# A change to a kernel

A Trainium2 kernel in raw Bass. Each change is traced through the code before it is run; then its result is given, and at the end why.

## The inputs

From the reference program:

~~~python
D_MODEL = 1024
BATCH = 1
SEQ = 1024
DEPTH = 2
N_A = DEPTH // 2
N_B = DEPTH - N_A
RET_HEADS = 4
RET_QK_DIM = D_MODEL // RET_HEADS
RET_V_DIM = 2 * D_MODEL // RET_HEADS
RET_CHUNK = 128
ROPE_BASE = 10000.0
RET_IN_WIDTH = 2 * RET_HEADS * RET_QK_DIM + 2 * RET_HEADS * RET_V_DIM
FOX_HEADS = 16
FOX_HEAD_DIM = D_MODEL // FOX_HEADS
Q_BLOCK = 128
FORGET_BIAS_CENTER = 2.0
D_FF = 4 * D_MODEL
EPS = 1e-6
MAX_POS_OFFSET = 4096
kernel_name = "yoco_retention_forgetting_attention_adaln"
_drawn_inputs = setup_inputs
def setup_inputs(seed: int = 0) -> dict:
    key = jax.random.key(seed)
    ks = jax.random.split(key, 24)
    f32 = jnp.float32
    D = D_MODEL
    def w(k, shape, fan_in, s=1.0):
        return jax.random.normal(k, shape, f32) * (s * fan_in ** -0.5)
    def gain(k, shape):
        return 1.0 + 0.02 * jax.random.normal(k, shape, f32)
    x = jax.random.normal(ks[0], (BATCH, SEQ, D), f32)
    c = jax.random.normal(ks[1], (BATCH, D), f32)
    offset = jax.random.randint(ks[2], (BATCH, 1), 0, MAX_POS_OFFSET, dtype=jnp.int32)
    positions = offset + jnp.arange(SEQ, dtype=jnp.int32)[None, :]
    return {
        "x": x,
        "c": c,
        "positions": positions,
        "norm_mix_gain": gain(ks[3], (DEPTH, D)),
        "norm_mlp_gain": gain(ks[4], (DEPTH, D)),
        "w_ada": w(ks[5], (DEPTH, D, 6 * D), D, 0.5),
        "b_ada": 0.02 * jax.random.normal(ks[6], (DEPTH, 6 * D), f32),
        "w_mlp_in": w(ks[7], (DEPTH, D, D_FF), D),
        "w_mlp_out": w(ks[8], (DEPTH, D_FF, D), D_FF),
        "ret_w_in": w(ks[9], (N_A, D, RET_IN_WIDTH), D),
        "ret_norm_gain": gain(ks[10], (N_A, RET_HEADS, RET_V_DIM)),
        "ret_w_out": w(ks[11], (N_A, RET_HEADS * RET_V_DIM, D), RET_HEADS * RET_V_DIM),
        "kv_norm_gain": gain(ks[12], (D,)),
        "kv_w_ada": w(ks[13], (D, 2 * D), D, 0.5),
        "kv_b_ada": 0.02 * jax.random.normal(ks[14], (2 * D,), f32),
        "kv_w": w(ks[15], (D, 2 * D + FOX_HEADS), D),
        "forget_bias": FORGET_BIAS_CENTER + 0.1 * jax.random.normal(ks[16], (FOX_HEADS,), f32),
        "k_norm_gain": gain(ks[17], (FOX_HEAD_DIM,)),
        "fox_w_in": w(ks[18], (N_B, D, 2 * D), D),
        "q_norm_gain": gain(ks[19], (N_B, FOX_HEAD_DIM)),
        "fox_w_out": w(ks[20], (N_B, D, D), D),
    }
def setup_inputs(seed=0):
    import zlib
    import numpy as np
    out = dict(_drawn_inputs(seed))
    spreads = {}
    factors = {'norm_mix_gain': 7.494,
     'norm_mlp_gain': 4.746,
     'ret_norm_gain': 8.0,
     'kv_norm_gain': 31.413,
     'kv_b_ada': 8.0,
     'forget_bias': 8.0,
     'k_norm_gain': 32.922,
     'q_norm_gain': 32.906}
    for name, (base, spread) in spreads.items():
        noise = np.random.default_rng([zlib.crc32(name.encode()), seed]).standard_normal(out[name].shape)
        drawn = base * np.exp(spread * noise) if base else spread * noise
        out[name] = __import__('jax').numpy.asarray(drawn.astype(out[name].dtype))
    for name, factor in factors.items():
        out[name] = (out[name] * factor).astype(out[name].dtype)
    return out
~~~

## The kernel

This version passes the check below. Parts that the changes do not touch are left out, as marked.

~~~python
from contextlib import ExitStack
import numpy as np
import concourse.bass as bass
from concourse import mybir
ALU = mybir.AluOpType
ACT = mybir.ActivationFunctionType
AX = mybir.AxisListType
F32 = mybir.dt.float32
F32R = mybir.dt.float32r
BF16 = mybir.dt.bfloat16
I32 = mybir.dt.int32
P = 128
D = 1024
S = 1024
KT = D // P
HALF = 512
# ... lines 17 to 24 left out
W_QK, W_V = 0, 8
W_RET = 16
W_MLP0 = 24
W_FK, W_FV = 28, 32
W_FQ, W_OG = 36, 40
W_FOX = 44
W_MLP1 = 48
A_QK, A_V, A_MLP0 = 8, 24, 56
A_FK, A_FF, A_FV, A_FQ, A_OG, A_MLP1, A_OUT = 60, 68, 69, 85, 93, 101, 105
# ... lines 34 to 36 left out
Z_RET, Z_MLP0, Z_FOX, Z_MLP1 = 0, 32, 36, 52
ZR_MLP1 = 36
# ... lines 39 to 44 stand in the diff
    def add(self, ins):
        ins.then_inc(self.sem, 1)
# ... lines 47 to 50 left out
    def loop(self, i, per, ahead=0):
        self.start, self.per = self.n, per
        self.run = i * per + ahead * per
# ... lines 54 to 56 left out
        self.run = 0
def build(nc, x, vec_a, vec_b, forget_bias, positions, w_ada, kv_w_ada, w_mlp_in, w_mlp_out, ret_w_in,
          ret_w_out, kv_w, fox_w_in, fox_w_out, ret_decay, out):
    with ExitStack() as ctx:
# ... lines 61 to 101 left out
        (misc,), (sq_high,), (q1_first, k1_first) = region(
            20 * 1024, [("misc", [P, 5, S], F32)], [("sq_high", [P, 2, S], F32R)], [("q1_first", [P, S], F32R), ("k1_first", [P, S], F32R)])
        (low_tiles,), (xb_hi, xb_lo) = region(
            8 * 1024, [("low_tiles", [P, 2, S], F32)], [("xb_hi", [P, S], F32R), ("xb_lo", [P, S], F32R)])
# ... lines 106 to 114 left out
        c_act = sb("c_act", [P, KT])
        lane_sum = sb("lane_sum", [P, P])
        ada_lanes = sb("ada_lanes", [P, 32])
# ... lines 118 to 127 left out
        rows_a, rows_b = low_tiles[0:112, 1, 0:P], low_tiles[0:67, 1, P:2 * P]
        wf_raw = low_tiles[:, 1, 2 * P:3 * P].rearrange("p (k n) -> p k n", n=FOX_HEADS)
        relu_out = low_tiles[:]
        t_stage = misc[:, 0:4, :].rearrange("p a (b n) -> p (a b) n", n=HALF)
        p_copy = low_tiles[:].rearrange("p a (b n) -> p (a b) n", n=HALF)
# ... lines 133 to 138 stand in the diff
        y_ret = misc[:, 0:2, :].rearrange("p a (b n) -> p (a b) n", n=HALF)
        y_sq = misc[:, 2, :].rearrange("p (b n) -> p b n", n=HALF)
        z_ret = misc[:, 3, :].rearrange("p (b n) -> p b n", n=HALF)
        rstd_ret = misc[:, 4, 0:HALF]
# ... lines 143 to 151 left out
        f_hi_row, f_lo_row, plus_row = (misc[0:FOX_HEADS, n, :] for n in (1, 0, 2))
        minus_row = low_tiles[0:FOX_HEADS, 1, :]
        MIX0_G, MLP_G, KV_G, RET_G, C_AT, KG, QG, FREQ = 0, 16, 32, 40, 56, 64, 65, 66
        ps = ctx.enter_context(nc.psum_tensor("ps", [P, 4, 2, HALF], F32))
# ... lines 156 to 161 stand in the diff
            return slice(hf * HALF, (hf + 1) * HALF)
        def h_item(b, pos):
# ... lines 164 to 194 left out
        ada_loaded = [sem(f"ada_loaded{i}") for i in range(2)]
# ... lines 196 to 204 left out
        ada_acc_done, ada_ps_done, ada_read = sem("ada_acc_done"), sem("ada_ps_done"), sem("ada_read")
        ada_turned = sem("ada_turned")
        angle_ready, c_trig_done = sem("angle_ready"), sem("c_trig_done")
        rot_done = sem("rot_done")
        hsq_ready, hsum_full = sem("hsq_ready"), sem("hsum_full")
        hsq_high_done, hsq_low_done = sem("hsq_high_done"), sem("hsq_low_done")
        hvar_ready, hrstd_done = sem("hvar_ready"), sem("hrstd_done")
        hn_done = sem("hn_done")
# ... lines 213 to 223 left out
        f_log_hi, f_sum_lo, f_saved = sem("f_log_hi"), sem("f_sum_lo"), sem("f_saved")
        qk_hi_done, qk_lo_done = sem("qk_hi_done"), sem("qk_lo_done")
        qk_hi_saved = [sem(f"qk_hi_saved{i}") for i in range(2)]
        fox_qk_loaded = [sem(f"fox_qk_loaded{i}") for i in range(3)]
        fox_v_loaded = [sem(f"fox_v_loaded{i}") for i in range(2)]
        first_qk_loaded, first_v_loaded, second_qk_loaded = (
            sem("first_qk_loaded"), sem("first_v_loaded"), sem("second_qk_loaded"))
        og_loaded, h_part_free = sem("og_loaded"), sem("h_part_free")
        s_full, s_read, max_split_done, max_loaded = (
# ... lines 233 to 255 left out
        HF0 = 4
# ... lines 257 to 298 left out
        V_ORDER, FV_ORDER = (0, 1, 2, 3, 4, 5, 6, 7), (2, 3, 4, 5, 6, 7, 0, 1)
# ... lines 300 to 304 left out
        FIRST_SRC = (1, 2, 4, 1, 2, 4)
# ... lines 306 to 323 left out
        for n, (b, i) in enumerate(P_OF):
# ... lines 325 to 327 left out
            for m in range(4):
                for at in ADDS[i]:
                    before = tile_adds.get((at, m), 0)
# ... lines 331 to 363 left out
        def split_part(t, first, count, n=HALF):
# ... lines 365 to 370 left out
        def in_batch(q, b, rows=sum_rows):
            raw = (lambda: raw_part(q, 0, 0, 8), lambda: rows(0, 2), lambda: rows(2, 2),
# ... lines 373 to 404 left out
        def t_split(ph, i, order=FIRST_LO):
            return first_at(ph, ("t", i), order)
        def in_split(ph, q, b, order=FIRST_LO):
# ... lines 408 to 429 left out
        def _(sp):
# ... lines 431 to 433 left out
            def load_pair(p, slot, src, first=False):
                if not first:
                    sp.wait_ge(lo_done, p - 1)
                dst = w_raw[:, slot, :].rearrange("p (k m) -> p k m", k=src.shape[1])
                sp.dma_start(dst, src).then_inc(w_loaded[slot], 16)
            def in_pair(w, col):
                return in_w(w)[:, :, bass.ds(col, 256)]
            def out_pair(w, row, j):
                rows = w[bass.ds(row, 512), :].rearrange("(k p) n -> p k n", p=P)
# ... lines 443 to 455 stand in the diff
                        col = w * D + g * 256
                        sp.dma_start(slabs[g][:, w, 4 * x:4 * x + 4, :], in_w(w_ada[0])[:, 4 * x:4 * x + 4, col:col + 256])\
# ... lines 458 to 465 left out
            load_slab(2)
            sp.wait_ge(a_full, 7)
# ... lines 468 to 494 stand in the diff
                else:
                    sp.wait_ge(split_lo_done, in_split(0, q - 2, 3))
                dst = w_raw[:, q % 2, :].rearrange("p (k m) -> p k m", k=KT)
# ... lines 498 to 518 stand in the diff
                sp.dma_start(xT[quarter(n // 2, n % 2)], x_quarter(n // 2, n % 2)).then_inc(x_moved[n], 16)
            with sp.Fori(1, RET_HEADS) as h:
                for j in range(2):
                    load_pair(h * 2 + (W_RET + j), j, out_pair(ret_w_out, h * 512, j))
            def mlp_loads(base, layer, d_end):
# ... lines 524 to 528 left out
                def load_in(q):
# ... lines 530 to 534 left out
                    sp.dma_start(dst, in_pair(w_mlp_in[layer], 512 + 256 * q)).then_inc(in_loaded[q % 2], 16)
# ... lines 536 to 546 left out
                def load_a(b, n, parts=(0, 1)):
                    kh, mh, kp = SLABS[b], n // 2, n % 2
                    row, each = (0, 16)[b] * P, kh // 2
                    src = w_mlp_out[layer][row:row + 2 * kh * P, mh * HALF:mh * HALF + HALF]
                    src = src.rearrange("(k two p) n -> two p k n", two=2, p=P)[kp]
                    for x in parts:
                        dst = blk_a[n][:, x * each * HALF:(x + 1) * each * HALF].rearrange("p (k n) -> p k n", n=HALF)
                        sp.dma_start(dst, src[:, x * each:x * each + each, :]).then_inc(blk_a_loaded[n][x], 16)
# ... lines 555 to 583 left out
                load_pair(base + 2, 0, out_pair(w_mlp_out[layer], 28 * P, 0))
                load_pair(base + 3, 1, out_pair(w_mlp_out[layer], 28 * P, 1), first=True)
            mlp_loads(W_MLP0, 0, D_MLP0)
            sp.dma_start(wf_raw, in_w(kv_w)[:, :, 2 * D:2 * D + FOX_HEADS]).then_inc(small_loaded, 16)
# ... lines 588 to 599 stand in the diff
                    row = fox_tiles(h)[2][68 + n:69 + n, :].bitcast(F32)
                    sp.dma_start(row, max_rows[8 * n:8 * n + 8, :]).then_inc(max_loaded, 16)
            for g in range(2):
                for j in range(2):
                    load_pair(g * 2 + (W_FOX + j), j, out_pair(fox_w_out, g * 512, j))
                for h in range(9) if g == 0 else range(9, FOX_HEADS):
                    if h == 0:
                        sp.wait_ge(h_part_free, 1)
                        for dst, src in head_parts(1)[:4]:
                            sp.dma_start(dst, src).then_inc(second_qk_loaded, 16)
# ... lines 610 to 619 left out
        def _(pool):
# ... lines 621 to 626 left out
            for m in (ident, ident_b):
                if m is ident_b:
                    for t in range(3, 8):
                        pool.dma_start(xin[t], x[t * P:(t + 1) * P, :]).then_inc(stage_dma[t], 16)
                    pool.dma_start(misc[:, 4, :].bitcast(I32), positions.partition_broadcast(P)).then_inc(pos_loaded, 16)
# ... lines 632 to 649 left out
            def sum_squares(a):
                for hf in range(2):
                    squares_before, sums_before = 16 * a - 8 + 8 * hf, 13 * (a - 1) + 7 * hf
                    for k in range(1, 8 - hf):
# ... lines 654 to 656 left out
                        before = squared[:, 0, half(hf)] if k == 1 else rstd[:, half(hf)]
# ... lines 658 to 716 left out
            def mlp(layer):
                def load_b(e):
                    n = prod_of[e]
                    b, i = P_OF[n]
                    src, before, _ = src_of[e]
# ... lines 722 to 820 left out
            def prep(p, slot, first=False):
                act.wait_ge(w_loaded[slot], (p // 2) * 16 + 16 if isinstance(p, int) else p * 8 + (16 - 8 * slot))
                if not first:
                    act.wait_ge(w_begun, p)
                nc.scalar.activation(w_hi[:, slot, :], w_raw[:, slot, :], ACT.Copy).then_inc(hi_done, 1)
# ... lines 826 to 1291 left out
        def _(dve):
            step = Tally(dve_step)
            TT, TS, STT = nc.vector.tensor_tensor, nc.vector.tensor_scalar, nc.vector.scalar_tensor_tensor
            def chain(ins):
                step.add(ins)
                dve.wait_ge(dve_step, step.now())
            def prep(p, slot):
# ... lines 1299 to 1323 stand in the diff
                ins.then_inc(ada_read, 1)
            def modulation(b, scale_at, gain_at):
                STT(out=mod[:, b, :], in0=ada[:, scale_at:scale_at + KT], scalar=1.0,
                    in1=vec[:, gain_at:gain_at + KT], op0=ALU.add, op1=ALU.mult).then_inc(mod_done, 1)
                dve.wait_ge(mod_done, b + 4)
            def scaled(b, pos):
# ... lines 1330 to 1332 left out
                STT(out=h_temp(b, pos), in0=xT[:, k, half(hf)], scalar=mod[:, b, k:k + 1], in1=rstd[:, half(hf)],
                    op0=ALU.mult, op1=ALU.mult).then_inc(xn_ready, 1)
# ... lines 1335 to 1339 left out
            def normed(b, first, last):
                for pos in range(first, last):
                    scaled(b, pos)
                    if pos > first:
                        h_low(b, pos - 1)
                h_low(b, last - 1)
# ... lines 1346 to 1375 left out
            def part(g, x):
# ... lines 1377 to 1380 left out
                for k in range(4 * x, 4 * x + 4):
                    raw = slabs[g][:, :, k, :]
# ... lines 1383 to 1387 left out
                    ins = STT(out=ada_part, in0=raw, scalar=c_act[:, k:k + 1], in1=ada_part, op0=ALU.mult, op1=ALU.add)
# ... lines 1389 to 1392 left out
            def first_columns(g):
# ... lines 1394 to 1396 left out
                ins = TT(both(ada), mod_ps(g)[:, 0:4].rearrange("p (w k) -> p w k", k=2), both(bias_a), ALU.add)
# ... lines 1398 to 1441 left out
            chain(TS(turns, angle, 1 / TWO_PI, MAGIC, ALU.mult, ALU.add))
            chain(TS(posf, turns, MAGIC, None, ALU.subtract))
            for c in (c1, c2, c3):
                chain(STT(out=angle, in0=posf, scalar=-c, in1=angle, op0=ALU.mult, op1=ALU.add))
# ... lines 1446 to 1457 stand in the diff
                chain(TT(t2, x2, sinT[:], ALU.mult))
                step.add(TT(x1, x1, cosT[:], ALU.mult))
                chain(TT(x2, x2, cosT[:], ALU.mult))
                step.add(TT(x1, x1, t2, ALU.subtract))
                TT(x2, x2, t1, ALU.add).then_inc(rot_done, 1)
# ... lines 1463 to 1498 stand in the diff
                minus = (quarter(0, 0), quarter(0, 0), quarter(1, 0), quarter(1, 1))[i]
                at = quarter(*plus)
# ... lines 1501 to 1510 left out
            def gate_t_low(i):
                raw, hi, lo = gate_t_tiles(i)
                dve.wait_ge(split_hi_done, t_split(0, i))
                TT(lo, raw, hi.bitcast(F32), ALU.subtract).then_inc(split_lo_done, 1)
# ... lines 1515 to 1526 left out
            def gate_low(q, b):
                raw, hi, lo = in_batch(q, b, gate_sum_rows)
                dve.wait_ge(split_hi_done, in_split(0, q, b))
                TT(lo, raw, hi.bitcast(F32), ALU.subtract).then_inc(split_lo_done, 1)
            def gate_add(q, n):
# ... lines 1532 to 1535 left out
                    dve.wait_ge(stage_dma[T_SLOT + 1 - n], T_G + 16 * q)
# ... lines 1537 to 1558 stand in the diff
            gate_t_low(2)
# ... lines 1560 to 1590 stand in the diff
                STT(out=x_half, in0=bank[ring[q % 4]], scalar=ada[:, gate + q % 8:gate + q % 8 + 1],
                    in1=x_half, op0=ALU.mult, op1=ALU.add).then_inc(d_free, 1)
            def next_input(a, b, first, d_end, gate, ring, next_pair, scale_at, gain_at):
# ... lines 1594 to 1622 left out
                h_low(b, 6)
# ... lines 1624 to 1630 stand in the diff
                if first:
# ... lines 1632 to 1635 left out
                def scores(c):
                    dve.wait_ge(score_full, h * 4 + (c + 1))
                    TT(rs[:, c % 2, :], bank[4 + c % 2][:, 0:384], decay[:, 0:384], ALU.mult).then_inc(score_done, 1)
# ... lines 1639 to 1647 left out
                def state(c, d):
                    dve.wait_ge(kv_full, h * 6 + (2 * c + d + 1))
                    STT(out=ret_state[:, d, :], in0=ret_state[:, d, :], scalar=chunk_decay[:], in1=bank[6 + d],
                        op0=ALU.mult, op1=ALU.add).then_inc(state_done, 1)
                def z(hf, v):
# ... lines 1653 to 1658 left out
                    STT(out=z_ret[:, v % 2, :], in0=y_ret[:, v, :], scalar=gain_now[:, v:v + 1],
                        in1=rg[:, v, cols], op0=ALU.mult, op1=ALU.mult).then_inc(y_used, 1)
                    dve.wait_ge(y_used, h * 8 + (4 * hf + v + 1))
                    dve.wait_ge(yrstd_done, h * 2 + (hf + 1))
                    TT(z_ret[:, v % 2, :], z_ret[:, v % 2, :], rstd_ret, ALU.mult).then_inc(z_ready, 1)
# ... lines 1664 to 1669 left out
                def add_squares(hf, v):
# ... lines 1671 to 1673 left out
                    before = y_sq[:, 0, :] if v == 1 else y_acc
# ... lines 1675 to 1725 left out
            def mlp(layer, w_base, a_base, z_base, ready_base, gate):
                def square(s, j, out):
                    dve.wait_ge(a_free, s * 4 + (a_base + j + 1))
                    src = relu_out[:, j % 2, :]
                    if len(out.shape) == 3:
                        src = src.rearrange("p (b n) -> p b n", n=HALF)
# ... lines 1732 to 1743 left out
                def token_sums(i):
# ... lines 1745 to 1751 left out
                    for k in range(4) if i else ():
                        if i == 2:
                            t3 = xT[:, k, half(1)]
                            dve.wait_ge(in_sum_done, t_summed(layer + 1, 1))
                            ins = STT(out=t3, in0=xT[:, 4 + k, half(1)], scalar=shift_diff[:, k:k + 1], in1=t3,
# ... lines 1757 to 1924 left out
            def head_norms(trips, w_base, a_base, u_base, gain_at, tiles_free, between=None, begun=False):
# ... lines 1926 to 1929 left out
                def low(u, j):
                    dve.wait_ge(qk_hi_done, u + (j + 1))
                    TT(stage[:, j, :], stage[:, j, :], qk_hi[:, j % 2, :].bitcast(F32), ALU.subtract)\
                        .then_inc(qk_lo_done, 1)
# ... lines 1934 to 1960 left out
            def forget_weights_low():
                nc.vector.memset(wf[:].bitcast(F32), 0.0).then_inc(wf_zero_lo, 1)
                dve.wait_ge(wf_hi_done, 1)
# ... lines 1964 to 1975 stand in the diff
            STT(out=f_soft, in0=f_val, scalar=-1.0, in1=f_val, op0=ALU.mult, op1=ALU.max).then_inc(f_sum_lo, 1)
            nc.vector.memset(f_one, 1.0)
            dve.wait_ge(f_log_hi, 2)
            chain(STT(out=f_soft, in0=f_val, scalar=0.0, in1=f_soft, op0=ALU.min, op1=ALU.subtract))
            nc.vector.tensor_tensor_scan(f_val, f_one, f_soft, 0.0, ALU.mult, ALU.add).then_inc(f_sum_lo, 1)
# ... lines 1981 to 1988 left out
            def row_max(h, t):
# ... lines 1990 to 1992 left out
                if h == 0:
                    nc.vector.tensor_reduce(neg_max[:, i:i + 1], tile[:, 0:w], AX.X, ALU.max, negate=True)\
                        .then_inc(s_read, 1)
                else:
                    nc.vector.tensor_tensor_reduce(out=tile[:, 0:w], in0=tile[:, 0:w], in1=row_mask[:, S - w:S],
                                                   scale=-1.0, scalar=3e38, op0=ALU.add, op1=ALU.min,
                                                   accum_out=neg_max[:, i:i + 1]).then_inc(s_read, 1)
            def split_max(h):
                dve.wait_ge(s_read, h * 9 + 8)
# ... lines 2002 to 2004 left out
            def copy_max(h):
                dve.wait_ge(s_full, h * 9 + 9)
                nc.vector.tensor_copy(max_rows, score_pair(h, 8)[0:16, 0:P]).then_inc(s_read, 1)
            def y_gate(h, n):
# ... lines 2009 to 2014 left out
                TT(y_fox[mine, cols], bank[6 + n][mine, :], log_sum[sums, n, :], ALU.mult).then_inc(y_read, 1)
# ... lines 2016 to 2018 left out
                TT(y_fox[mine, cols], y_fox[mine, cols], fog[mine, cols], ALU.mult).then_inc(y_gated, 1)
            def z_low(pr, n):
                cols = slice(HALF * n, HALF * (n + 1))
                dve.wait_ge(z_hi_done, Z_FOX + pr * 2 + n + 1)
                TT(z_lo[:, pr % 4, cols], y_fox[:, cols], z_hi[:, pr % 4, cols].bitcast(F32), ALU.subtract)\
# ... lines 2024 to 2030 stand in the diff
            for t in (4, 5):
# ... lines 2032 to 2042 left out
            def next_max(h, tiles):
                if h + 1 < FOX_HEADS:
# ... lines 2045 to 2050 stand in the diff
                    next_max(h, (6, 7))
                else:
# ... lines 2053 to 2083 left out
        def _(pe):
            MM = nc.tensor.matmul
            mean_of_all = mean_all[:, 0:1].broadcast_to([P, P])
            def split_product(outs, hi, lo, b_hi, b_lo, k, last_k, begin, end, first_k=0):
                first, last = k == first_k, k == last_k
# ... lines 2089 to 2148 left out
            def ada_sums(chunk, ada_ps=ada_ps):
                pe.wait_ge(ada_turned, chunk)
                pe.wait_ge(ada_read, chunk)
                MM(ada_ps[:, 0:32], lane_sum[:], ada_lanes[:], start=True, stop=True,
                   skip_group_check=True).then_inc(ada_ps_done, 1)
# ... lines 2154 to 2230 left out
            def v_unit(i, w_base, a_base, order, between=None, upper_free=None):
                for slot in range(2):
                    pe.wait_ge(lo_done, i * 2 + (w_base + slot + 1))
                    for n, t in enumerate(order):
                        if slot == 0 and n in (0, 2):
                            pe.wait_ge(a_free, i * 8 + (a_base - (n == 0)))
                        if slot == 0 and t == 4 and upper_free:
                            pe.wait_ge(*upper_free)
                        tokens = slice(t * P, (t + 1) * P)
                        for k in range(4):
                            kt, cols = slot * 4 + k, slice(k * HALF, (k + 1) * HALF)
                            m = MM(bank[t], h_hi[:, kt, tokens], w_hi[:, slot, cols], start=kt == 0, stop=False)
                            if n == 0 and k == 0:
                                m.then_inc(w_begun, 1)
                            MM(bank[t], h_hi[:, kt, tokens], w_lo[:, slot, cols], start=False, stop=False)
                            m = MM(bank[t], h_lo[:, kt, tokens], w_hi[:, slot, cols], start=False, stop=kt == KT - 1)
                        if slot == 1:
                            m.then_inc(a_full, 1)
                        if slot == 1 and t == 5 and between:
                            pe.wait_ge(a_free, i * 8 + (a_base + 1))
                            between()
# ... lines 2252 to 2275 left out
            def in_body(i, w_base, a_base, after=None, b=None, between=None, half_way=None):
                if b is not None:
                    in_two_units(i * 2 + w_base, 0, i * 4 + a_base, a_base % 2, b, between or half_way)
                    for j in (2, 3):
                        in_unit(i * 2 + (w_base + 1), 1, j % 2, i * 4 + (a_base + j), (a_base + j) % 2)
                        if after and j == 2:
                            after(0)
                            after(1)
                    return
                for j in range(4):
                    in_unit(i * 2 + (w_base + j // 2), j // 2, j % 2, i * 4 + (a_base + j), (a_base + j) % 2)
                    if after and j:
                        after(j - 1)
                if after:
                    after(3)
# ... lines 2291 to 2318 left out
            for j in (2, 3):
                in_unit(W_QK + 1, 1, j % 2, A_QK + j, (A_QK + j) % 2)
            in_two_units(W_QK + 2, 0, A_QK + 4, A_QK % 2, 0)
# ... lines 2322 to 2338 stand in the diff
                def turn(c):
                    if c == 0 and first:
# ... lines 2341 to 2380 left out
                                   start=b == 0, stop=b == 1)
                        m.then_inc(kv_full, 1)
# ... lines 2383 to 2389 stand in the diff
                    for vt in range(VT):
                        for b, cols in ((0, slice(P, P + C)), (1, slice(0, P))):
# ... lines 2392 to 2408 left out
                    pe.wait_ge(ysq_added, h * 6 + (3 * hf + 3))
                    MM(bank[7 if hf else 4], mean_of_all, y_acc, start=True, stop=True).then_inc(yvar_full, 1)
# ... lines 2411 to 2417 stand in the diff
                turn(1)
                across(1)
# ... lines 2420 to 2443 left out
            def mlp(layer, w_base, a_base, d_base, z_base, b, between, after):
                def product(n):
                    i, at = P_OF[n][1], (n + 1) % 2 * 4
                    for e in pieces_of[n]:
# ... lines 2448 to 2450 left out
                        for k in range(2):
                            first = e == pieces_of[n][0] and k == 0
                            last = e == pieces_of[n][-1] and k == 1
# ... lines 2454 to 2488 left out
            def head_sums(u, j):
                pe.wait_ge(hsq_low_done, u + (j + 1))
                if j >= 2:
                    pe.wait_ge(hvar_ready, u + (j - 1))
# ... lines 2493 to 2495 left out
                m.then_inc(hsum_full, 1)
# ... lines 2497 to 2506 left out
            for k in range(KT):
                for hf in range(2):
                    for h in (h_hi, h_lo):
                        m = MM(bank[2 * (A_FF % 2) + hf], wf[:, k, :], h[:, k, half(hf)], start=k == 0 and h is h_hi,
# ... lines 2511 to 2518 stand in the diff
                job, i = h * 9 + t, 7 - t
                a1, b1, a2, b2 = fox_tiles(h)
                if t == 0 and h == 0:
                    pe.wait_ge(hvar_ready, 16)
# ... lines 2523 to 2530 left out
                if job >= 2:
                    pe.wait_ge(s_read, job - 1)
# ... lines 2533 to 2541 left out
            def max_transpose(h):
                pe.wait_ge(max_split_done, h * 2 + 2)
                pe.wait_ge(s_read, h * 9 + 7)
# ... lines 2545 to 2560 left out
            def values(h, n):
# ... lines 2562 to 2574 left out
                MM(bank[6 + hf][:, HALF - w:HALF], keys, probs[:, probs_slot(e), 0:w],
                   start=b == 0, stop=n in (HF0 - 1, NF - 1)).then_inc(pv_done, 1)
# ... lines 2577 to 2598 left out
            for i in range(2):
                for j in range(4 if i == 0 else 2):
# ... lines 2601 to 2606 stand in the diff
            for h in range(FOX_HEADS):
                logits(h, 0)
                logits(h, 1)
# ... lines 2610 to 2615 stand in the diff
                        if n == transpose_at(h):
                            max_transpose(h + 1)
                    values(h, n)
                if h % 8 == 7:
                    g = h // 8
                    pe.wait_ge(s_read, min(h + 2, FOX_HEADS) * 9)
# ... lines 2622 to 2643 left out
def kernel(x, c, positions, norm_mix_gain, norm_mlp_gain, w_ada, b_ada, w_mlp_in, w_mlp_out, ret_w_in,
# ... lines 2645 to 2651 left out
    ahead = np.arange(S)[None, :] - np.arange(P)[:, None]
# ... lines 2653 to 2676 left out
~~~

## The check

Each version is built for the chip and then run in the instruction-level simulator with its race detector on. The run must end, and the outputs must be finite and agree with the reference within bounds. A version can fail by a data race, a semaphore race, a deadlock, NaN or inf, wrong values, a read of memory that it has not written, or a refusal by the build. The simulator fills memory that was never written with NaN and refuses most reads of bytes that still belong to an earlier tile.

## Change 1, to the kernel above

~~~diff
--- before.py
+++ after.py
@@ -39,6 +39,7 @@
 E_QK, E_V, E_FK, E_FV, E_FQ, E_OG = 16, 80, 80, 112, 112, 144
 T_V, T_G, T_FK, T_FV, T_FQ = 16, 144, 272, 272, 336
 ADA0, ADA1, ADAKV = 0, 48, 96
+CHUNK_AT = {2: 2, 3: 3, 4: 4, 5: 5, 6: 6, 7: 7, 8: 12, 9: 13, 10: 8, 11: 9, 12: 10, 13: 11}
 class Tally:
     def __init__(self, sem):
         self.sem, self.n, self.run = sem, 0, 0
@@ -133,6 +134,7 @@
         c22_kept = misc[:, 4, 0:HALF]
         ada_raw = misc[:, 0:2, :]
         ada_acc = misc[:, 2, :]
+        ada_raw_fv, ada_acc_fv = misc[:, 3:5, :], low_tiles[:, 1, :]
         ada_part = low_tiles[:, 1, HALF:S].rearrange("p (a n) -> p a n", n=2 * P)
         slab_m, slab_s = (t[:, 0:4, :].rearrange("p (w a) (b n) -> p w (a b) n", w=2, n=2 * P) for t in (misc, stage))
         slabs = (slab_h[:], slab_m, slab_s, slab_t[:])
@@ -156,6 +158,7 @@
         pair = [ps[:, b, :, :].rearrange("p a n -> p (a n)") for b in range(4)]
         bank = [ps[:, b // 2, b % 2, :] for b in range(8)]
         ada_ps, ada_ps_v, ada_ps_g = bank[6], bank[0], bank[3]
+        ada_ps_fv, ada_ps_og, ada_ps_fox = bank[2], bank[4], bank[7]
         def stat_ps(a, hf):
             return bank[hf + (4 if a == 3 else 0)]
         def half(hf):
@@ -443,13 +446,18 @@
                 return rows[:, :, j * 512:(j + 1) * 512]
             def half_pair(w, j, col):
                 return w[j * 512:(j + 1) * 512, bass.ds(col, 512)].rearrange("(k p) n -> p k n", p=P)
-            def ada_load(chunk, k, w, col):
-                if isinstance(chunk, int) and chunk == 2 and k < 2:
+            def ada_load(at, k, raw=ada_raw):
+                chunk = CHUNK_AT[at]
+                if (at, k) < (2, 2):
                     sp.wait_ge(columns_full, 4)
                 else:
-                    sp.wait_ge(ada_acc_done, chunk * 8 + (k - 17))
-                sp.dma_start(ada_raw[:, k % 2, :], w[k * P:(k + 1) * P, bass.ds(col, 1024)])\
-                  .then_inc(ada_loaded[k % 2], 16)
+                    sp.wait_ge(ada_acc_done, at * 8 + (k - 17))
+                w = kv_w_ada if chunk >= 12 else w_ada[chunk // 6]
+                col = chunk % 6 * 1024
+                sp.dma_start(raw[:, k % 2, :], w[k * P:(k + 1) * P, col:col + 1024]).then_inc(ada_loaded[k % 2], 16)
+            def ada_loads(at, first, last, raw=ada_raw):
+                for k in range(first, last):
+                    ada_load(at, k, raw)
             def load_slab(g):
                 for x in range(2):
                     for w in range(2):
@@ -468,27 +476,32 @@
             sp.wait_ge(sq_ready, 7)
             load_pair(1, 1, in_pair(ret_w_in, 256), first=True)
             load_slab(3)
-            def body(p, srcs, chunk, w_a, col_a, ahead=False):
-                if ahead:
-                    for j in range(2):
-                        load_pair(p + (2 + j), j, srcs[j])
-                for j in range(2):
-                    if not ahead:
-                        load_pair(p + (2 + j), j, srcs[j])
-                    for k in range(4 * j, 4 * j + 4):
-                        ada_load(chunk, k, w_a, col_a)
-            body(W_QK, [in_pair(ret_w_in, 512 + 256 * j) for j in range(2)], 2, w_ada[0], 2048, True)
-            with sp.Fori(1, 3) as i:
-                body(i * 2 + W_QK, [in_pair(ret_w_in, i * 512 + 512 + 256 * j) for j in range(2)],
-                     i + 2, w_ada[0], i * 1024 + 2048)
+            def key_pair(p):
+                load_pair(p, p % 2, in_pair(ret_w_in, 256 * p))
+            def value_pair(p):
+                load_pair(p, p % 2, half_pair(ret_w_in, p % 2, 2048 + (p - W_V) // 2 * 512))
             def x_quarter(hf, kh):
                 return x_s[4 * kh:4 * kh + 4, :, half(hf)].rearrange("k p n -> p k n")
-            body(W_V - 2, [half_pair(ret_w_in, j, 2048) for j in range(2)], 5, w_ada[0], 5120)
+            key_pair(2)
+            key_pair(3)
+            ada_loads(2, 0, 4)
+            key_pair(4)
+            ada_loads(2, 4, 8)
+            key_pair(5)
+            key_pair(6)
+            ada_loads(3, 0, 4)
+            key_pair(7)
+            ada_loads(3, 4, 8)
+            value_pair(W_V)
+            ada_loads(4, 0, 4)
+            value_pair(W_V + 1)
+            ada_loads(4, 4, 8)
             for n in range(4):
                 sp.dma_start(x_quarter(n // 2, n % 2), xT[quarter(n // 2, n % 2)]).then_inc(x_moved[n], 16)
-            with sp.Fori(0, 3) as i:
-                body(i * 2 + W_V, [half_pair(ret_w_in, j, i * 512 + 2560) for j in range(2)],
-                     i + 6, w_ada[1], i * 1024)
+            for i in range(3):
+                for j in range(2):
+                    value_pair(W_V + 2 * i + 2 + j)
+                    ada_loads(5 + i, 4 * j, 4 * j + 4)
             def load_gate(q):
                 if q < 2:
                     sp.wait_ge(lo_done, W_V + 7 + q)
@@ -498,21 +511,14 @@
                 sp.dma_start(dst, in_pair(ret_w_in, 4096 + 256 * q)).then_inc(in_loaded[q % 2], 16)
             for j in range(2):
                 load_gate(j)
-                for k in range(4 * j, 4 * j + 4):
-                    ada_load(9, k, w_ada[1], 3072)
             for q in range(NG):
-                w_a, col_a = ((w_ada[1], 4096), (w_ada[1], 5120), (kv_w_ada, 0), (kv_w_ada, 1024))[q // 2]
-                k0 = 4 * (q % 2)
-                for k in range(k0, k0 + 2):
-                    ada_load(10 + q // 2, k, w_a, col_a)
+                ada_loads(8 + q // 4, q % 4 * 2, q % 4 * 2 + 2)
                 if q + 2 < NG:
                     load_gate(q + 2)
                 else:
                     j = q + 2 - NG
                     sp.wait_ge(split_lo_done, in_split(0, q, 3))
                     load_pair(W_RET + j, j, out_pair(ret_w_out, 0, j), first=True)
-                for k in range(k0 + 2, k0 + 4):
-                    ada_load(10 + q // 2, k, w_a, col_a)
             sp.wait_ge(c_added, added(0, NG - 1, 3))
             sp.wait_ge(ret_second_loaded, 48)
             for n in range(4):
@@ -588,12 +594,28 @@
             with sp.Fori(0, 2) as i:
                 for j in range(2):
                     load_pair(i * 2 + (W_FK + j), j, in_pair(kv_w, i * 512 + 256 * j))
-            with sp.Fori(0, 2) as i:
-                for j in range(2):
-                    load_pair(i * 2 + (W_FV + j), j, half_pair(kv_w, j, i * 512 + 1024))
-            with sp.Fori(0, 4) as i:
-                for j in range(2):
-                    load_pair(i * 2 + (W_FQ + j), j, in_pair(fox_w_in, i * 512 + 256 * j))
+            def fv_pair(n):
+                load_pair(W_FV + n, n % 2, half_pair(kv_w, n % 2, n // 2 * 512 + 1024))
+            def fox_pair(n):
+                load_pair(W_FQ + n, n % 2, in_pair(fox_w_in, n * 256))
+            fv_pair(0)
+            fv_pair(1)
+            for j in range(2):
+                sp.wait_ge(qk_hi_saved[j], 64)
+            sp.wait_ge(qk_lo_done, 8)
+            ada_loads(10, 0, 4, ada_raw_fv)
+            fv_pair(2)
+            ada_loads(10, 4, 8, ada_raw_fv)
+            fv_pair(3)
+            ada_loads(11, 0, 4, ada_raw_fv)
+            fox_pair(0)
+            ada_loads(11, 4, 8, ada_raw_fv)
+            for n in range(1, 8):
+                fox_pair(n)
+            sp.wait_ge(hsum_full, 16)
+            sp.wait_ge(f_saved, 160)
+            ada_loads(12, 0, 8)
+            ada_loads(13, 0, 8)
             def save_max(h):
                 sp.wait_ge(s_read, h * 9 + 9)
                 for n in range(2):
@@ -1299,25 +1321,28 @@
                 dve.wait_ge(hi_done, p + 1)
                 TT(w_lo[:, slot, :], w_raw[:, slot, :], w_hi[:, slot, :].bitcast(F32), ALU.subtract)\
                     .then_inc(lo_done, 1)
-            def ada_tile(chunk, k):
-                dve.wait_ge(ada_loaded[k % 2], (chunk - 2) * 64 + (16 * (k // 2) + 16))
-                raw = ada_raw[:, k % 2, :]
+            def ada_tile(at, k, ring=ada_raw, acc=ada_acc):
+                dve.wait_ge(ada_loaded[k % 2], (at - 2) * 64 + (16 * (k // 2) + 16))
+                raw = ring[:, k % 2, :]
                 if k == 0:
-                    ins = TS(ada_acc, raw, c_act[:, 0:1], None, ALU.mult)
+                    dve.wait_ge(ada_turned, at - 1)
+                    ins = TS(acc, raw, c_act[:, 0:1], None, ALU.mult)
                 else:
-                    dve.wait_ge(ada_acc_done, chunk * 8 + (k - 16))
-                    ins = STT(out=ada_acc, in0=raw, scalar=c_act[:, k:k + 1], in1=ada_acc,
-                              op0=ALU.mult, op1=ALU.add)
+                    dve.wait_ge(ada_acc_done, at * 8 + (k - 16))
+                    ins = STT(out=acc, in0=raw, scalar=c_act[:, k:k + 1], in1=acc, op0=ALU.mult, op1=ALU.add)
                 ins.then_inc(ada_acc_done, 1)
                 if k == KT - 1:
-                    ada_turn(chunk)
-            def ada_turn(chunk):
-                dve.wait_ge(ada_acc_done, chunk * 8 - 8)
-                nc.vector.tensor_reduce(ada_lanes[:], ada_acc.rearrange("p (b n) -> p b n", n=32), AX.X, ALU.add,
+                    ada_turn(at, acc)
+            def ada_turn(at, acc):
+                dve.wait_ge(ada_acc_done, at * 8 - 8)
+                nc.vector.tensor_reduce(ada_lanes[:], acc.rearrange("p (b n) -> p b n", n=32), AX.X, ALU.add,
                                         apply_transpose=True).then_inc(ada_turned, 1)
-            def ada_lane_columns(chunk, src=ada_ps):
-                dve.wait_ge(ada_ps_done, chunk - 1)
-                cols = bass.ds(chunk * 8, 8)
+            def ada_tiles(at, first, last, ring=ada_raw, acc=ada_acc):
+                for k in range(first, last):
+                    ada_tile(at, k, ring, acc)
+            def ada_lane_columns(at, src=ada_ps):
+                dve.wait_ge(ada_ps_done, at - 1)
+                cols = slice(CHUNK_AT[at] * 8, CHUNK_AT[at] * 8 + 8)
                 for a in range(4):
                     rows = slice(32 * a, 32 * a + 32)
                     ins = TT(ada[rows, cols], src[rows, a:32:4], bias_a[rows, cols], ALU.add)
@@ -1446,12 +1471,11 @@
             TS(sinT[:], angle, PI, -PI, ALU.min, ALU.max).then_inc(angle_ready, 1)
             dve.wait_ge(angle_ready, 1)
             STT(out=cosT[:], in0=sinT[:], scalar=-1.0, in1=sinT[:], op0=ALU.mult, op1=ALU.max).then_inc(angle_ready, 1)
-            def ada_tiles(chunk, j):
-                for k in ((0, 1, 2), (3, 4, 5), (6, 7), ())[j]:
-                    ada_tile(chunk, k)
             dve.wait_ge(c_trig_done, 3)
             def rotary(unit, j):
                 dve.wait_ge(a_free, unit + (A_QK + j + 2))
+                if unit + j:
+                    dve.wait_ge(rot_done, (unit + j) // 2)
                 x1, x2 = stage[:, j, :], stage[:, j + 1, :]
                 t1, t2 = stage[:, T_SLOT, :], stage[:, T_SLOT + 1, :]
                 step.add(TT(t1, x1, sinT[:], ALU.mult))
@@ -1463,36 +1487,27 @@
             def first_trip():
                 prep(W_QK + 2, 0)
                 rotary(0, 0)
-                for k in range(3):
-                    ada_tile(2, k)
+                ada_tiles(2, 0, 3)
                 rotary(0, 2)
             def second_trip():
                 prep(W_QK + 3, 1)
-                for k in range(3, KT):
-                    ada_tile(2, k)
+                ada_tiles(2, 3, 8)
                 rotary(4, 0)
                 prep(W_QK + 4, 0)
-                for k in range(4):
-                    ada_tile(3, k)
+                rotary(4, 2)
                 ada_lane_columns(2)
-                for k in range(4, KT):
-                    ada_tile(3, k)
-                rotary(4, 2)
-            def qk_trip(i, before=None):
-                for j in range(4):
-                    if j % 2 == 0:
-                        prep(i * 2 + (W_QK + j // 2 + 1), (j // 2 + 1) % 2)
-                    if before and j == 1:
-                        before()
-                    ada_tiles(i + 2, j)
-                    if j == 3:
-                        ada_lane_columns(i + 2)
-                    if j % 2:
-                        rotary(i * 4, j - 1)
+            def later_trip(i):
+                prep(i * 2 + (W_QK + 1), 1)
+                ada_tiles(i + 1, 0, 6)
+                rotary(i * 4, 0)
+                prep(i * 2 + (W_QK + 2), 0)
+                ada_tiles(i + 1, 6, 8)
+                rotary(i * 4, 2)
+                ada_lane_columns(i + 1)
             first_trip()
             second_trip()
-            qk_trip(2, before=lambda: ada_lane_columns(3))
-            qk_trip(3)
+            later_trip(2)
+            later_trip(3)
             def gate_t_sums(i):
                 out = xT[(quarter(0, 0), quarter(1, 1), quarter(1, 0), quarter(0, 1))[i]]
                 plus = ((1, 0), (1, 1), (1, 1), (0, 1))[i]
@@ -1537,22 +1552,21 @@
                 TT(g_tiles[:, row, :], gate_banks(q)[at], g_kept[kept], ALU.add).then_inc(c_added, 1)
             def v_trip(i):
                 prep(i * 2 + (W_V + 1), 1)
-                for k in range(KT):
-                    ada_tile(i + 6, k)
                 if i < 3:
+                    ada_tiles(5 + i, 0, 8)
                     prep(i * 2 + (W_V + 2), 0)
             v_trip(0)
             for n in range(4):
                 dve.wait_ge(x_moved[n], 16)
             gate_t_sums(0)
-            ada_lane_columns(6, ada_ps_v)
+            ada_lane_columns(5, ada_ps_v)
             v_trip(1)
             gate_t_sums(2)
-            ada_lane_columns(7, ada_ps_v)
+            ada_lane_columns(6, ada_ps_v)
             v_trip(2)
             gate_t_sums(1)
             gate_t_sums(3)
-            ada_lane_columns(8, ada_ps_v)
+            ada_lane_columns(7, ada_ps_v)
             gate_t_low(0)
             v_trip(3)
             gate_sums(0)
@@ -1560,31 +1574,26 @@
             gate_t_low(1)
             gate_low(0, 0)
             gate_low(0, 1)
-            ada_lane_columns(9, ada_ps_v)
             gate_low(0, 2)
             gate_t_low(3)
             gate_low(0, 3)
             for q in range(NG):
-                chunk = 10 + q // 2
                 if q:
                     gate_low(q, 3)
                 if q + 1 < NG:
                     gate_sums(q + 1)
                     gate_low(q + 1, 0)
-                if q and q % 2 == 0:
-                    ada_lane_columns(chunk - 1, ada_ps_g)
-                for k in range(4 * (q % 2), 4 * (q % 2) + 2):
-                    ada_tile(chunk, k)
+                if q == 4:
+                    ada_lane_columns(8, ada_ps_g)
+                ada_tiles(8 + q // 4, q % 4 * 2, q % 4 * 2 + 2)
                 if q + 1 < NG:
                     gate_low(q + 1, 1)
                 for n in range(3):
                     gate_add(q, n)
                 if q + 1 < NG:
                     gate_low(q + 1, 2)
-                for k in range(4 * (q % 2) + 2, 4 * (q % 2) + 4):
-                    ada_tile(chunk, k)
             prep(W_RET, 0)
-            ada_lane_columns(13, ada_ps_g)
+            ada_lane_columns(9, ada_ps_g)
             def add_job(d_job, q, gate, ring):
                 dve.wait_ge(d_full, d_job + (q + 1))
                 x_half = xT[:, q % 8, half(q // 8)]
@@ -1624,7 +1633,7 @@
                 h_low(b, 7)
                 dve.wait_ge(rstd_done, 2 * a + 1 + FIRST_ROOTS)
                 normed(b, 8, 16)
-            dve.wait_ge(ada_read, 14)
+            dve.wait_ge(ada_read, 10)
             def ret_head(h, add, first=False):
                 chain(nc.vector.tensor_copy(gain_now[:], vec[:, bass.ds(h * VT + RET_G, VT)]))
                 decay, q_scale = (rdec_first, qdec_first) if first else (rdec, qdec)
@@ -1964,12 +1973,21 @@
                 dve.wait_ge(small_loaded, 64)
                 TT(wf[:, :, 32:32 + H16], wf_raw, wf[:, :, 0:H16].bitcast(F32), ALU.subtract).then_inc(wf_zero_lo, 1)
             head_norms(2, W_FK, A_FK, 0, KG, (stat_full, 5 + FIRST_ROOTS), forget_weights_low)
-            for n in range(1, 5):
-                prep(W_FV + n, n % 2)
+            fv_places = ada_raw_fv, ada_acc_fv
+            prep(W_FV + 1, 1)
+            ada_tiles(10, 0, 8, *fv_places)
+            prep(W_FV + 2, 0)
+            ada_tiles(11, 0, 4, *fv_places)
+            ada_lane_columns(10, ada_ps_fv)
+            ada_tiles(11, 4, 8, *fv_places)
+            prep(W_FV + 3, 1)
+            prep(W_FV + 4, 0)
             for j in range(4):
                 dve.wait_ge(stage_dma[j], E_FV)
             modulation(3, ADA1 + 8, MIX0_G + 8)
-            normed(3, 0, 16)
+            normed(3, 0, 8)
+            ada_lane_columns(11, ada_ps_fv)
+            normed(3, 8, 16)
             f_val, f_soft, f_one = (misc[0:H16, n, :] for n in (0, 1, 2))
             dve.wait_ge(a_free, A_FF + 1)
             chain(TT(f_val, f_val, misc[32:32 + H16, 0, :], ALU.add))
@@ -2024,7 +2042,11 @@
                     .then_inc(z_lo_done, 1)
             prep(W_OG + 1, 1)
             nc.vector.memset(fv_first[:, :, 64:128], 1.0).then_inc(ones_set, 1)
+            ada_tiles(12, 0, 8)
             prep(W_OG + 2, 0)
+            ada_tiles(13, 0, 4)
+            ada_lane_columns(12, ada_ps_og)
+            ada_tiles(13, 4, 8)
             for t in range(4):
                 row_max(0, t)
             prep(W_OG + 3, 1)
@@ -2045,6 +2067,8 @@
                     for t in tiles:
                         row_max(h + 1, t)
             for h in range(FOX_HEADS):
+                if h == 0:
+                    ada_lane_columns(13, ada_ps_fox)
                 if h % 8 == 0:
                     next_max(h, (0, 1, 2, 3, 4, 5))
                     y_gate(h, 0)
@@ -2322,17 +2346,16 @@
             in_unit(W_QK + 3, 1, 0, A_QK + 6, A_QK % 2)
             ada_sums(2)
             in_unit(W_QK + 3, 1, 1, A_QK + 7, (A_QK + 1) % 2)
-            in_body(2, W_QK, A_QK, b=0, half_way=lambda hf, k: ada_sums(3) if (hf, k) == (0, KT - 1) else None)
+            in_body(2, W_QK, A_QK, b=0)
+            ada_sums(3)
+            in_body(3, W_QK, A_QK, b=0)
             ada_sums(4)
-            in_body(3, W_QK, A_QK, b=0)
-            ada_sums(5)
-            with pe.Fori(0, 4) as i:
-                pe.wait_ge(ada_read, i + 6)
-                v_unit(i, W_V, A_V, V_ORDER, lambda: ada_sums(i + 6, ada_ps=ada_ps_v))
-            pe.wait_ge(ada_read, 10)
+            for i in range(4):
+                pe.wait_ge(ada_read, i + 5)
+                v_unit(i, W_V, A_V, V_ORDER, (lambda: ada_sums(i + 5, ada_ps=ada_ps_v)) if i < 3 else None)
             for q in range(NG):
                 in_products(0, q, ((A_V + 25, A_V + 26, A_V + 27), (A_MLP0, 0, 0)), gate_t_tiles, gate_banks,
-                            (lambda: ada_sums(9 + q // 2, ada_ps=ada_ps_g)) if q and q % 2 == 0 else None)
+                            (lambda: ada_sums(8, ada_ps=ada_ps_g)) if q == 4 else None)
             def ret_head(h, after=None, first=False):
                 def of(c):
                     return (rq_first, rk_first, rv_first) if first and c < 2 else (rq, rk, rv)
@@ -2383,7 +2406,7 @@
                 def inside(c):
                     pe.wait_ge(score_done, h * 4 + (c + 1))
                     if c == 0 and first:
-                        pe.wait_ge(ada_read, 14)
+                        pe.wait_ge(ada_read, 10)
                     if c == 2:
                         pe.wait_ge(y_copied, h * 8 + 4)
                     v, at = of(c)[2], C * (c % 2)
@@ -2411,7 +2434,7 @@
                 turn(0)
                 score(0)
                 if first:
-                    ada_sums(13, ada_ps=ada_ps_g)
+                    ada_sums(9, ada_ps=ada_ps_g)
                 state(0)
                 score(1)
                 inside(0)
@@ -2511,8 +2534,11 @@
                                stop=k == KT - 1 and h is h_lo)
             m.then_inc(a_full, 1)
             sums_of_last_two(4)
-            with pe.Fori(0, 2) as i:
-                v_unit(i, W_FV, A_FV, FV_ORDER, upper_free=(hvar_ready, 8))
+            for i in range(2):
+                if i:
+                    pe.wait_ge(ada_read, 11)
+                v_unit(i, W_FV, A_FV, FV_ORDER, lambda: ada_sums(10 + i, ada_ps=ada_ps_fv), upper_free=(hvar_ready, 8))
+            pe.wait_ge(ada_read, 12)
             in_body(0, W_FQ, A_FQ, lambda j: head_sums(8, j), 3)
             in_body(1, W_FQ, A_FQ, lambda j: head_sums(12, j), 3, after_trip(8))
             def score_tile(h, t):
@@ -2601,6 +2627,11 @@
                     in_unit(i * 2 + (W_OG + j // 2), j // 2, j % 2, i * 4 + (A_OG + j), (A_OG + j) % 2)
                     if (i, j) == (0, 0):
                         sums_of_last_two(12)
+                    if (i, j) == (0, 2):
+                        pe.wait_ge(hvar_ready, 16)
+                        ada_sums(12, ada_ps=ada_ps_og)
+                    if (i, j) == (0, 3):
+                        pe.wait_ge(ada_read, 13)
                     for t in {(0, 3): (0, 1), (1, 0): (2, 3), (1, 1): (4, 5)}.get((i, j), ()):
                         score_tile(0, t)
             last_og_units()
@@ -2610,6 +2641,11 @@
                 for n in range(NF):
                     if n + 2 < NF:
                         logits(h, n + 2)
+                    if (h, n) == (0, 0):
+                        pe.wait_ge(s_read, 9)
+                        ada_sums(13, ada_ps=ada_ps_fox)
+                    if (h, n) == (0, HF0):
+                        pe.wait_ge(ada_read, 14)
                     if h + 1 < FOX_HEADS:
                         for t in tiles_at(h, n):
                             score_tile(h + 1, t)
~~~

### Trace

1. Hunks in order.
 - `CHUNK_AT` maps queue places 2..13 to modulation chunks.
 - `ada_raw_fv` is `misc[:, 3:5]`, `ada_acc_fv` is `low_tiles[:, 1]`.
 - New PSUM names: banks 2, 4 and 7.
 - `ada_load(at, k, raw)` now counts by place. The SP loads for QK and V are unrolled, and the gate phase carries places 8 and 9.
 - SP loads places 10 and 11 in the FV phase, and 12 and 13 after `fox_pair(7)`, into `ada_raw`.
 - DVE: `ada_tile` gains `ada_turned`, `rotary` gains `rot_done`, and the trips are rearranged. The tiles and columns of places 10..13 move to the FV, OG and fox phases.
 - PE: `ada_sums` is renumbered, with new sums on banks 2, 4 and 7.

2. Load counts. Does `ada_acc_done >= at*8 + (k - 17)` still free the right slot? For (2,2) it is 1, so tile 0 is done. For (5,0) it is 23, so tile 6 of place 4 is done, the last user of slot 0. For (13,7) it is 94, meaning 11*8+6 tiles, through tile 5 of place 13, the previous user of slot 1. `ada_loaded` needs (at-2)*64+16*(k//2)+16: four loads per slot per place. The counts agree.

3. Accumulator and lanes. `ada_tile` at k = 0 waits `ada_turned >= at - 1`, so the previous reduce has ended; this closes the accumulator. `ada_lanes` needs PE to have read place at-1 before the turn of place at. `ada_lane_columns(at)` waits `ada_ps_done >= at - 1` and stands on DVE before tile 7 of place at+1 each time: 2 before later_trip(2), 3 and 4 at the trip ends, 5..7 after v_trip(0..2), 8 at q = 4 before place 9, 9 after `prep(W_RET, 0)`, 10 between tiles 3 and 4 of place 11, 11 between `normed(3, 0, 8)` and `normed(3, 8, 16)`, 12 likewise inside place 13. Closed.

4. QK trips. SP issues pairs 2,3, ada 2 first half, 4, ada 2 second half, 5, 6, ada 3 first half, 7, ada 3 second half, 8. `key_pair(4)` waits `lo_done >= 3`, which prep 2 gives. DVE in later_trip(2) does prep 5, then tiles 0..5 of place 3; loads 4 and 5 stand behind `key_pair(7)`, which needs `lo_done >= 6`, prep 5. No cycle. later_trip(3): prep 7, then tiles of place 4 behind pair 9, needing `lo_done >= 8`. Fine.

5. Rotary. With ada work removed between `rotary(4,0)` and `rotary(4,2)`, could t1 be rewritten while the former add reads it? `rot_done >= (unit + j)//2` is 3 for (4,2), exactly the earlier rotaries. The new wait closes it.

6. V and gate. PE `v_unit(0)` waits `ada_read >= 5`, given by columns 4. Its sums for place 5 use bank 0 after `a_free` base+1. `v_unit(1)` waits 6, columns 5. `v_unit(3)` has no sums, so the removed `ada_read >= 10` has nothing left to guard. Place 8 is summed at q = 4 on bank 3, place 9 at the start of `ret_head`, where both waits of 14 become 10, equal to columns 9. Chunks 12 and 13 are produced at places 8 and 9, before KV use, and chunks 6 and 7 at places 6 and 7.

7. FV. Are `misc[:, 3:5]` bytes free? SP waits both `qk_hi_saved` at 64 (four saves of 16 each) and `qk_lo_done >= 8`, consistent with that buffer's last readers; its definition is left out. Place 10 tiles follow prep FV+1, and pair FV+3 needs only prep FV+1. Tiles 4..7 of place 11 stand behind `fox_pair(0)`, needing `lo_done >= W_FV + 3`, prep FV+2, already done. `v_unit(1)` waits `ada_read >= 11`, reached before prep FV+3. Bank 2 is the first FV tile, freed by the wait in `v_unit`. No deadlock appears.

8. OG. Places 12 and 13 load into `ada_raw = misc[:, 0:2, :]`. SP first waits `hsum_full >= 16` and `f_saved >= 160`. Those cover `sq_high` and the forget rows. The region line gives a third occupant: `[("q1_first", [P, S], F32R), ("k1_first", [P, S], F32R)]`, two 4 KiB rows, in the 20 KiB region that misc fills entirely. The companion region, with `low_tiles` of 8 KiB against `xb_hi, xb_lo` of 8 KiB, shows that the lists are alternatives over the same bytes. Laid from the region's start, they are misc rows 0 and 1, the ones `ada_raw` uses.

9. When are `q1_first` and `k1_first` live? The names, next to `first_qk_loaded` and `a1, b1, a2, b2 = fox_tiles(h)`, point to the first fox head; the body of `fox_tiles` is left out. Scores of head 0 begin on PE at (i, j) = (0, 3): `pe.wait_ge(ada_read, 13)`, then `score_tile(0, 0)` and `(0, 1)`. So the head-0 operands must be loaded by then, and they stay needed through tile 7.

10. Meanwhile `ada_read >= 13` means only columns 12. DVE then runs `ada_tiles(13, 4, 8)`, and SP load (13,7) waits just `ada_acc_done >= 94`. Could anything order these writes around head 0's operands? The score tiles 0 and 1 need no `s_read` (`if job >= 2`), and no wait in the new SP lines names `first_qk_loaded` or the scores. The diff leaves the first-head loads unchanged, and the printed SP stream between `fox_pair` and `save_max` holds none of them, so another queue or a left-out line issues them. The Trainium skill's DMA page states that nothing orders DMAs across engines except a completion wait. The ada loads and the q1/k1 loads thus write the same bytes, and PE reads them, without an order.

11. Remaining sums. Bank 4 for place 12 waits `hvar_ready >= 16`, and score tiles follow `ada_read >= 13`. Bank 7 for place 13 waits `s_read >= 9`, and PE waits `ada_read >= 14` at n = HF0 before bank 7 values. DVE runs columns 13 first in the h loop, after all head-0 maxima. These close.

12. Weighing: counts, lanes and PSUM close. The riskiest access is the reuse of misc rows 0 and 1 in the OG phase, where the first fox head's q and k appear to live. The placement rests partly on left-out bodies, but the printed region line supports it. The forecast is that the race detector reports overlapping accesses there; changed values would come second.

Verdict before the run: it fails with a data race (chance of passing: 36 in 100).

### Result

The version failed with a data race.

~~~text
RaceCondition: Single-core race (core 0)
WRITE(q1_first) without proper synchronization with prior op WRITE(misc) that updates ada_loaded0 to 656, but this WRITE only waited on ada_loaded0 >= 640. Both are SDMA packets (numbered per (queue, engine) ring, over the whole run, in the order their producers registered them): prior is packets on HWDGE queue of SP (qSPDynamicHW) engines 0,1,2,3,4,5,6,7,8,9,10,11,12,13,14,15 (#202 on engine 0); current is packets on SWDGE queue 0 (qPoolDynamic) engines 0,1,2,3,4,5,6,7,8,9,10,11,12,13,14,15 (#214 on engine 0): different DMA queues, and nothing but a waited semaphore orders packets across queu [cut]
Prior Instruction I-460 :  SP DMACopy wait:S[ada_acc_done]>=79 out=[dt.float32@misc_set:[[5120, 128], [1, 1024]]] in=[dt.float32@w_ada_set+6295552:[[6144, 128], [1, 1024]]] queue=qSPDynamicHW mode=Copy oob_is_err=True cce_op=AluOpType.bypass single_packet=False ant_dge_precooked=True  update:S[ada_loaded0]+=16
Current Instruction I-1283 :  PL DMACopy wait:S[hn_done]>=18 out=[dt.float32@q1_first_set:[[1024, 64], [1, 1024]]] in=[dt.float32@fq_lo_s_set:[[1024, 64], [1, 1024]]] queue=qPoolDynamic mode=Copy oob_is_err=True cce_op=AluOpType.bypass single_packet=False ant_dge_precooked=False  update:S[first_qk_loaded]+=16
~~~

## Trying a fix

Steps 8 to 10 found this fault. Prior I-460 is the place-12, k = 0 load: 12*8 - 17 = 79, raising `ada_loaded0` from 640 to 656. It and I-1283 both write `misc` row 0. Moving places 12 and 13 to rows 3 and 4, outside `q1_first` and `k1_first`, needs `qk_hi` (likely there) drained after its second use. The message is cut after "across queu".

~~~diff
--- before.py
+++ after.py
@@ -615,6 +615,9 @@
             sp.wait_ge(hsum_full, 16)
             sp.wait_ge(f_saved, 160)
-            ada_loads(12, 0, 8)
-            ada_loads(13, 0, 8)
+            for j in range(2):
+                sp.wait_ge(qk_hi_saved[j], 128)
+            sp.wait_ge(qk_lo_done, 16)
+            ada_loads(12, 0, 8, ada_raw_fv)
+            ada_loads(13, 0, 8, ada_raw_fv)
             def save_max(h):
                 sp.wait_ge(s_read, h * 9 + 9)
@@ -2043,9 +2046,9 @@
             prep(W_OG + 1, 1)
             nc.vector.memset(fv_first[:, :, 64:128], 1.0).then_inc(ones_set, 1)
-            ada_tiles(12, 0, 8)
+            ada_tiles(12, 0, 8, ada_raw_fv)
             prep(W_OG + 2, 0)
-            ada_tiles(13, 0, 4)
+            ada_tiles(13, 0, 4, ada_raw_fv)
             ada_lane_columns(12, ada_ps_og)
-            ada_tiles(13, 4, 8)
+            ada_tiles(13, 4, 8, ada_raw_fv)
             for t in range(4):
                 row_max(0, t)
~~~

Rows 3 and 4 lie outside the two 4 KiB tensors, and the accumulator stays in row 2, guarded by `f_saved`. The eight query units should double the key counts to 128 and 16, and `fox_pair(7)` already passes before them, so no cycle appears. The risks are a different number of query saves, which would deadlock if smaller, and a left-out view of rows 2 to 4 in the first fox head. A pass is somewhat more likely than not. Chance of passing: 66 in 100.

The patched version passed the check.

The pass confirms that rows 3 and 4 can hold both places and that the counts 128 and 16 are reached, which was a guess at left-out lines; nothing was run on a chip. The patch cures the fault and keeps places 12 and 13 in the OG phase. Their first load now also waits for the query saves. By the region line `sp.wait_ge(hsum_full, 16)` probably no longer guards the new rows.

## Why change 1 failed

The deciding rule is that only a waited semaphore orders packets across queues. The message states it, and the Trainium skill's DMA page agrees that a DMA is ordered after an earlier one by waiting for the earlier one's completion semaphore, and that nothing else orders DMAs across the engines. Before the change all modulation chunks were loaded by the gate phase, and DVE passed `dve.wait_ge(ada_read, 14)` before the retention heads, so no such load was left when the first fox head was filled. A chip could be harmed, since weight rows may replace the queries or the reverse (not run).

The trace in hindsight. The forecast was right, and steps 8 to 10 decided it. Step 8 placed the two tiles "from the region's start" by inference, and step 9 took their lifetime from names, `fox_tiles` being left out. Step 10 guessed "another queue or a left-out line"; the message settles it as Pool. Steps 7 and 11 also leaned on left-out lines, for the last readers of misc rows 3 and 4 and the end of the head-0 maxima; the patched version, which keeps those parts, raised no complaint.

To carry over. When loads into a shared staging buffer are moved to a later phase, list every alternative name in its region line and find which queue fills each one then, and what wait orders that fill against the moved loads.
